# A change to a kernel

A Trainium2 kernel in raw Bass. Each change is traced through the code before it is run; then its result is given, and at the end why.

## The inputs

From the reference program:

~~~python
D_MODEL = 1024
BATCH = 1
SEQ = 256
DEPTH = 1
SSD_HEADS = 16
SSD_HEAD_DIM = 64
SSD_INNER = SSD_HEADS * SSD_HEAD_DIM
SSD_GROUPS = 2
SSD_STATE = 128
SSD_CONV = 4
SSD_CHUNK = 128
CONV_CH = SSD_INNER + 2 * SSD_GROUPS * SSD_STATE
SB_HEADS = 8
SB_HEAD_DIM = 64
SB_INNER = SB_HEADS * SB_HEAD_DIM
SB_BLOCK = 128
N_BRANCH = 2
MEM_LEN = 256
XA_HEADS = 4
XA_HEAD_DIM = 128
XA_INNER = XA_HEADS * XA_HEAD_DIM
N_EXPERTS = 32
TOP_K = 4
D_FF = D_MODEL
SWIGLU_LIMIT = 7.0
SWIGLU_ALPHA = 1.702
MOE_BLOCK = 256
EPS = 1e-6
SPLIT_Z = SSD_INNER
SPLIT_XBC = SPLIT_Z + CONV_CH
SPLIT_DT = SPLIT_XBC + SSD_HEADS
SPLIT_Q = SPLIT_DT + SB_INNER
SPLIT_K = SPLIT_Q + SB_INNER
SPLIT_V = SPLIT_K + SB_INNER
N_IN = SPLIT_V + N_BRANCH * D_MODEL
kernel_name = "hybrid_ssd_stickbreak_moe_block"
~~~

The reference program's inputs, by name, type and shape:

~~~text
x: float32 [1, 256, 1024]
mem: float32 [1, 256, 1024]
g_mix: float32 [1, 1024]
w_in: float32 [1, 1024, 6160]
conv_w: float32 [1, 4, 1536]
conv_b: float32 [1, 1536]
dt_bias: float32 [1, 16]
a_log: float32 [1, 16]
d_skip: float32 [1, 16]
g_ssd: float32 [1, 1024]
w_ssd_out: float32 [1, 1024, 1024]
w_sb_out: float32 [1, 512, 1024]
w_out: float32 [1, 1024, 1024]
g_xattn: float32 [1, 1024]
g_mem: float32 [1, 1024]
w_xq: float32 [1, 1024, 512]
w_xkv: float32 [1, 1024, 1024]
w_xo: float32 [1, 512, 1024]
g_moe: float32 [1, 1024]
w_router: float32 [1, 1024, 32]
b_router: float32 [1, 32]
w_gu: float32 [1, 32, 1024, 2048]
b_gu: float32 [1, 32, 2048]
w_down: float32 [1, 32, 1024, 1024]
b_down: float32 [1, 32, 1024]
g_final: float32 [1024]
~~~

## The kernel

This version passes the check below. Parts that the changes do not touch are left out, as marked.

~~~python
from contextlib import ExitStack
import numpy as np
import concourse.bass as bass
from concourse import mybir
F32 = mybir.dt.float32
F32R = mybir.dt.float32r
BF16 = mybir.dt.bfloat16
U32 = mybir.dt.uint32
I32 = mybir.dt.int32
ALU = mybir.AluOpType
ACT = mybir.ActivationFunctionType
AX = mybir.AxisListType
P = 128
D = 1024
T = 256
TB = T // P
KD = D // P
EPS = 1e-6
H_SSD, PD, NST, GRP = 16, 64, 128, 2
# ... lines 20 to 23 left out
H_XA, DX = 4, 128
NE, TOPK, FF = 32, 4, 1024
# ... lines 26 to 32 left out
RING = 12
CH = 2048
SW = 512
# ... lines 36 to 42 left out
PAIRS = 10
OLD_PAIRS = 8
GU_PR = KD // 2
EXP_PR = GU_PR + FF // P // 4
# ... lines 47 to 63 left out
for _n, _s in enumerate(STRIPES):
    FIRST.setdefault(_s[0], _n)
CHUNKS = [(n, c) for n, st in enumerate(STRIPES) for c in range(st[3] // 4)]
CHUNKS.remove((FIRST["xv"], 1))
CHUNKS.insert(CHUNKS.index((FIRST["xq"], 1)) + 1, (FIRST["xv"], 1))
CHUNK_AT = {c: i for i, c in enumerate(CHUNKS)}
FRONT_CH = len(CHUNKS)
EMPTIED = sorted(range(len(STRIPES)), key=lambda n: CHUNK_AT[(n, STRIPES[n][3] // 4 - 1)])
def emptied(n):
    if STRIPES[n][0] == "xbc":
        return "conv", 4 * (n + 1)
    before = EMPTIED[:EMPTIED.index(n) + 1]
    return STRIPES[n][5], sum(STRIPES[i][5] == STRIPES[n][5] and STRIPES[i][0] != "xbc" for i in before)
def products_done(n):
    return CHUNK_AT[(n, STRIPES[n][3] // 4 - 1)] + 1
SPLIT = 3
KT = 4
RING_SPLIT = RING - 2 * SPLIT - 1
LO_DVE = 2
LAST_RAW = FRONT_CH - RING_SPLIT
X_SLOT, HALF_SLOT = RING_SPLIT, RING_SPLIT + 1
def slot(m):
    return m % RING_SPLIT
def filled(m):
    return 16 * sum(slot(i) == slot(m) for i in range(m + 1))
LO_HALF = KT // 2
def lo_tile(m, k):
    if m == 0:
        return ("dve", k + 1) if k < LO_HALF else ("pool", k - LO_HALF + 1)
    if m < LO_DVE:
        return "dve", KT * m - LO_HALF + k + 1
    return "pool", LO_HALF + KT * (m - LO_DVE) + k + 1
def lo_counts(m):
    return dict(lo_tile(m, k) for k in range(KT))
def lo_count(m):
    return lo_tile(m, KT - 1)
def hi_count(m, k):
# ... lines 101 to 115 stand in the diff
def dn_at(n, c):
# ... lines 117 to 129 stand in the diff
XLO = {TR_MERGED: (2, 4)}
K_BANK = (5, 7, 4, 6)
SQUARED = {"x": 1, "y": 5, "mem": 7, "h1": 8, "h2": 10, "final0": 11, "final1": 12}
ROW_MIX, ROW_XATTN, ROW_MEM, ROW_SSD = 0, KD, 2 * KD, 3 * KD
ROW_CW = 4 * KD
ROW_CB = ROW_CW + CONV * NCB
ROWS = ROW_CB + NCB
def build(nc, x, mem, g_mix, w_in, conv_w, conv_b, dt_bias, a_log, d_skip, g_ssd, w_ssd_out,
          w_sb_out, w_out, g_xattn, g_mem, w_xq, w_xkv, w_xo, g_moe, w_router, b_router,
          w_gu, b_gu, w_down, b_down, g_final, out):
    mats = {"w_in": w_in[0], "w_xkv": w_xkv[0], "w_ssd_out": w_ssd_out[0], "w_sb_out": w_sb_out[0],
            "w_out": w_out[0], "w_xq": w_xq[0], "w_xo": w_xo[0]}
    ctx = ExitStack()
    with ctx:
        def sb(name, shape, dt=F32):
            return ctx.enter_context(nc.sbuf_tensor(name, shape, dt))
        def sem(name):
            return ctx.enter_context(nc.semaphore(name))
        def aligned():
            return -(-nc.sbuf_base // 32) * 32
        aligned_of = {}
        ring_at = aligned()
        ring = sb("ring", [P, RING, CH])
        h_at = aligned()
        h = sb("h", [P, TB, D])
        nT_at = aligned()
        nT = sb("nT", [P, KD, T])
        once = nc.alloc_sbuf_tensor_at("once", [P, 2, CH], F32, offset=h_at)
        xT_hi = nc.alloc_sbuf_tensor_at("xT_hi", [P, KD, T], F32R, offset=ring_at + RING_SPLIT * CH * 4)
        xT_lo = nc.alloc_sbuf_tensor_at("xT_lo", [P, KD, T], F32R, offset=nT_at)
# ... lines 160 to 170 stand in the diff
        kv = sb("kv", [P, CH])
        small = sb("small", [P, CH])
# ... lines 173 to 185 stand in the diff
        u_strict = sb("u_strict", [P, P])
        front_tri = sb("front_tri", [P, 4, P])
        nones, u_incl, l_strict, nl_incl = (front_tri[:, i, :] for i in range(4))
        identx = sb("identx", [P, TABW])
        iota_s = sb("iota_s", [P, SLOTS])
        iota_e = sb("iota_e", [P, NE])
        wr = sb("wr", [P, KD, NE])
        gmoe = sb("gmoe", [P, KD])
        head_rows = sb("head_rows", [P, 3, H_SSD])
        brt = sb("brt", [P, NE])
        ss = sb("ss", [P, 16])
        mhalf = sb("mhalf", [P, 4])
        lg = sb("lg", [P, TB, NE])
        top8 = sb("top8", [P, TB, 8])
        idx8 = sb("idx8", [P, TB, 8], U32)
        idxf = sb("idxf", [P, TB, TOPK])
        g4 = sb("g4", [P, TB, TOPK])
        rsm = sb("rsm", [P, 8])
        xas = sb("xas", [P, 3, 2 * H_XA])
        mask = sb("mask", [P, TB, NE])
        gate_d = sb("gate_d", [P, TB, NE])
        gateT = sb("gateT", [2 * NE, TB, P])
        cnt_f = sb("cnt_f", [P, 1])
        cnt_i = sb("cnt_i", [P, 1], I32)
        w_dt = nc.alloc_sbuf_tensor_at("w_dt", [P, KD, H_SSD], F32, offset=aligned_of["xs"])
        w_dt_hi, w_dt_lo = (nc.alloc_sbuf_tensor_at(f"w_dt_{part}", [P, KD, H_SSD], F32R,
                                                    offset=aligned_of["junk"] + i * KD * H_SSD * 4)
                            for i, part in enumerate(("hi", "lo")))
        mem_lo = nc.alloc_sbuf_tensor_at("mem_lo", [P, KD, T], F32R, offset=aligned_of["xs"])
        mem_hi = nc.alloc_sbuf_tensor_at("mem_hi", [P, KD, T], F32R, offset=kv_at)
        sb_hi = nc.alloc_sbuf_tensor_at("sb_hi", [P, SB_IN // P, T], F32R, offset=aligned_of["qT"])
        sb_lo = nc.alloc_sbuf_tensor_at("sb_lo", [P, SB_IN // P, T], F32R, offset=aligned_of["scr"])
        o_hi, o_lo = (nc.alloc_sbuf_tensor_at(f"o_{name}", [P, H_XA, T], F32R,
                                              offset=aligned_of["scr"] + i * H_XA * T * 4)
                      for i, name in enumerate(("hi", "lo")))
        kT = kv[:, 0:D].rearrange("p (c t) -> p c t", t=T)
        v = kv[:, D:].rearrange("p (b d) -> p b d", b=TB)
# ... lines 223 to 228 left out
        z = xbuf[:, 0:TB * D].rearrange("p (b d) -> p b d", b=TB)
        xw = xbuf[:, TB * D:TB * D + D]
        merged = z
        xdt = xn
        memx = xn
        xkT = xn[:, 0, :].rearrange("p (c t) -> p c t", t=T)
        xv = xn[:, 1, :].rearrange("p (b d) -> p b d", b=TB)
        dfac = scr[:, 0:2, :]
        efac = scr[:, 2:4, :]
        s0 = scr[:, 0:2, :]
        dtT = scr[0:H_SSD, 2, 0:T]
        gfac = scr2
        SBC = 3 * P
        xcf = xcT[:].rearrange("p c t -> p (c t)")
        sp = [xcf[:, 768 * i:768 * (i + 1)].rearrange("p (a b) -> p a b", a=2) for i in range(2)]
        wsb = [xcf[:, 768 * (2 + i):768 * (3 + i)].rearrange("p (a b) -> p a b", a=2) for i in range(2)]
        xqT = kT
        hn2 = xn
        prob = xbuf[:, 0:TB * D].rearrange("p (u m) -> p u m", m=T)
        probT = small[:].rearrange("p (h m t) -> p h m t", h=H_XA, m=TB)
        rankx, gatex = (junk_t[:, i * TB * TABW:(i + 1) * TB * TABW].rearrange("p (b e) -> p b e", b=TB)
                        for i in range(2))
        bgu = front_tri[:].rearrange("p a b -> p (a b)")
        bdn = h[:, 0, 0:SW]
        gfin = h[:, 1, :]
        xgT = [xs[:].rearrange("p b d -> p (b d)").rearrange("p (k s) -> p k s", k=KD),
               nT]
        gl = xbuf[:, 0:512]
        ul = xbuf[:, 512:1024]
        sg = xbuf[:, 1024:1536]
        actv = xbuf[:, 1536:2048]
        actT = xbuf[:, 2048:2560].rearrange("p (c s) -> p c s", c=4)
        yb = xbuf[:, 2560:3072]
        onehot = scr[:, 0, :].rearrange("p (b e s) -> p b e s", b=TB, e=GE)
        gatehot = scr[:, 1:3, :].rearrange("p b (e u s) -> p b e u s", e=GE, u=2)
        oh4 = scr[:, 2, 0:TB * TOPK * NE].rearrange("p (b j e) -> p b j e", b=TB, j=TOPK)
        ohg = xbuf[:, 2048:2048 + TB * TOPK * NE].rearrange("p (b j e) -> p b j e", b=TB, j=TOPK)
# ... lines 266 to 288 stand in the diff
        x_in, prm_in, dtw_in, mem_in, late_in, moe_in, gf_in = map(
            sem, ("x_in", "prm_in", "dtw_in", "mem_in", "late_in", "moe_in", "gf_in"))
        slot_full = [sem(f"slot_full{i}") for i in range(RING_SPLIT)]
        pair_full = [sem(f"pair_full{i}") for i in range(PAIRS)]
        over_full = [sem(f"over_full{i}") for i in range(OLD_PAIRS)]
        chunk_used = sem("chunk_used")
        consts = sem("consts")
        sq_done = sem("sq_done")
        rstd, mean_sq = sem("rstd"), sem("mean_sq")
        hi_ready, xhi_ready, xlo_ready = sem("hi_ready"), sem("xhi_ready"), sem("xlo_ready")
        lo_ready = {"dve": sem("lo_ready_dve"), "pool": sem("lo_ready_pool")}
        normed, normed_act, sq_dve = sem("normed"), sem("normed_act"), sem("sq_dve")
        tr_done, tr_out = sem("tr_done"), sem("tr_out")
        x_hi, x_hi_dve, x_lo, y_hi, y_lo, m_hi, m_lo, h_hi, h_lo = map(
            sem, ("x_hi", "x_hi_dve", "x_lo", "y_hi", "y_lo", "m_hi", "m_lo", "h_hi", "h_lo"))
        table_in = sem("table_in")
        pt_done, pcol_ready = sem("pt_done"), sem("pcol_ready")
        tap_out, conv_done, silu_done = sem("tap_out"), sem("conv_done"), sem("silu_done")
        stripe_out = {"act": sem("stripe_out_act"), "dve": sem("stripe_out_dve"), "conv": conv_done}
        dt_hi, dt_lo, dt_chan, dt_taken = map(sem, ("dt_hi", "dt_lo", "dt_chan", "dt_taken"))
        dt_proj, dt_raw, dt_exp, dt_log, a_ready, da_ready = map(
            sem, ("dt_proj", "dt_raw", "dt_exp", "dt_log", "a_ready", "da_ready"))
        cs_done, cs_exp, cb_done, cbm_ready = map(sem, ("cs_done", "cs_exp", "cb_done", "cbm_ready"))
        xs_tr, xs_out, xdt_ready = sem("xs_tr"), sem("xs_out"), sem("xdt_ready")
        d_ready, seg_done, e_ready, g_ready, ydiag = map(
            sem, ("d_ready", "seg_done", "e_ready", "g_ready", "ydiag"))
        y_taken = sem("y_taken")
        xw_ready, st_done, st_out, yoff_done, yoff_taken = map(
            sem, ("xw_ready", "st_done", "st_out", "yoff_done", "yoff_taken"))
        silu_z, gate_sig, y_full = sem("silu_z"), sem("gate_sig"), sem("y_full")
        sb_lg, sb_exp, sb_log, sb_sp, sb_acc, sb_min, sb_w, sb_wm, sb_o, sb_out = map(
            sem, ("sb_lg", "sb_exp", "sb_log", "sb_sp", "sb_acc", "sb_min", "sb_w", "sb_wm", "sb_o", "sb_out"))
        xa_lg, xa_max, xa_exp, xa_prob, xa_tr, xa_trout, xa_o, xa_oout, xa_olo = map(
            sem, ("xa_lg", "xa_max", "xa_exp", "xa_prob", "xa_tr", "xa_trout", "xa_o", "xa_oout", "xa_olo"))
        xq_half, xq_out, xa_trout_dve, xo_half, h2_added, h2_act, h2_dve, wr_ready = map(
            sem, ("xq_half", "xq_out", "xa_trout_dve", "xo_half", "h2_added", "h2_act", "h2_dve", "wr_ready"))
        rt_done, rt_max, rt_exp, rt_mask, rk_done, rk_ready, gt_out = map(
            sem, ("rt_done", "rt_max", "rt_exp", "rt_mask", "rk_done", "rk_ready", "gt_out"))
        hot_ready, gathered, gather_out = sem("hot_ready"), sem("gathered"), sem("gather_out")
        gl_ready, gu_read, sg_ready, act_ready = map(
            sem, ("gl_ready", "gu_read", "sg_ready", "act_ready"))
        ht_done, ht_out, at_done, at_out, yb_ready, comb_done, y_done, yb_last, up_ready, \
            gatehot_made, sel_ready = map(
            sem, ("ht_done", "ht_out", "at_done", "at_out", "yb_ready", "comb_done", "y_done",
                  "yb_last", "up_ready", "gatehot_made",
                  "sel_ready"))
        dve_step, act_step = sem("dve_step"), sem("act_step")
        out_sem, out_ready = sem("out_sem"), sem("out_ready")
        tail_full, seeded, bdn_in, once_in = sem("tail_full"), sem("seeded"), sem("bdn_in"), sem("once_in")
        block = ctx.enter_context(nc.Block())
        def low_part(eng, ops, name, m, tiles=range(KT)):
            eng.wait_ge(slot_full[slot(m)], filled(m))
            for k in tiles:
                eng.wait_ge(hi_ready, hi_count(m, k))
                c = slice(k * SW, (k + 1) * SW)
                ops.tensor_tensor(w_lo[:, m % SPLIT, c], ring_slot(m)[:, c], w_hi[:, m % SPLIT, c],
                                  ALU.subtract).then_inc(lo_ready[name], 1)
        def overflow_cond(eng):
            eng.wait_ge(rk_ready, 2)
# ... lines 348 to 356 stand in the diff
                if tail is None:
                    sp_.dma_start(dst, src).then_inc(full, 16)
                else:
# ... lines 360 to 381 stand in the diff
                sp_.dma_start(prow[row:row + n, :], vec[0].rearrange("(k p) -> k p", p=P)).then_inc(prm_in, 16)
            sp_.dma_start(prow[ROW_CW:ROW_CB, :],
                          conv_w[0].rearrange("j (k p) -> (j k) p", p=P)).then_inc(prm_in, 16)
            for m, (n, c) in enumerate(CHUNKS):
                _, mat, col, _, _, _ = STRIPES[n]
                if m >= RING_SPLIT:
                    for eng, count in lo_counts(m - RING_SPLIT).items():
                        sp_.wait_ge(lo_ready[eng], count)
                src = mats[mat][c * 4 * P:(c + 1) * 4 * P, col:col + SW]
                sp_.dma_start(ring_slot(m).rearrange("p (k n) -> p k n", k=4),
                              src.rearrange("(k p) n -> p k n", p=P)).then_inc(slot_full[slot(m)], 16)
                if m == RING_SPLIT - 1:
                    sp_.dma_start(w_dt[:], w_in[0, :, COL_DT:COL_Q].rearrange("(k p) n -> p k n", p=P)
                                  ).then_inc(dtw_in, 16)
# ... lines 396 to 437 stand in the diff
                        sp_.dma_start(bdn[quadrant(half), :], b_down[0, :, half * SW:(half + 1) * SW]
                                      ).then_inc(bdn_in, 16)
                    sp_.dma_start(gfin, g_final.partition_broadcast(P)).then_inc(gf_in, 16)
                for c in range(DN_PR):
                    if n >= 2:
                        m = dn_at(n - 1, c)
                        pair_free(m)
                        fetch_down(main_pair(m), n - 1, c, main_full(m),
                                   tail_full if m == MAIN_PR - 1 else None)
            def overflow_pairs(it, g):
                for j in range(BODY):
                    for c in range(EXP_PR):
                        m = j * EXP_PR + c
                        sp_.wait_ge(chunk_used, it * STEP_PR + (FRONT_CH + MAIN_PR + m - OLD_PAIRS + 1))
                        w, full = pair_home(m % OLD_PAIRS), over_full[m % OLD_PAIRS]
                        if c < GU_PR:
                            fetch_gate_up(w, g * BODY + j, c, full)
                        else:
                            fetch_down(w, g * BODY + j, c - GU_PR, full)
            with sp_.If(overflow_cond(sp_)):
                sp_.wait_ge(chunk_used, FRONT_CH + MAIN_PR)
                with sp_.Fori(0, NPASS - 1) as p_:
                    with sp_.Fori(0, NIT) as g:
                        overflow_pairs(p_ * NIT + g, g)
            for b in range(TB):
                sp_.wait_ge(out_ready, b + 1)
                sp_.dma_start(out[0, b * P:(b + 1) * P, :], xn[:, b, :]).then_inc(out_sem, 16)
            sp_.wait_ge(out_sem, 16 * TB)
        @block.gpsimd
        def _(pool):
            def root(name, c0, cols, width, dve_sums=0):
                pool.wait_ge(sq_done, SQUARED[name])
                if dve_sums:
                    pool.wait_ge(sq_dve, dve_sums)
                s = ss[:, c0:c0 + cols]
                nc.gpsimd.tensor_scalar(s, s, 1.0 / width, EPS, ALU.mult, ALU.add).then_inc(mean_sq, 1)
# ... lines 474 to 477 left out
            nc.gpsimd.memset(ident[:], 0.0).then_inc(consts, 1)
# ... lines 479 to 482 left out
            nc.gpsimd.affine_select(out=ident[:], in_=ident[:], compare_op=ALU.not_equal, fill=1.0, base=0,
                                    pattern=[[-1, P]], channel_multiplier=1).then_inc(consts, 1)
            for dst, src, pat, cm, op in ((u_incl, ones, 1, -1, ALU.is_ge), (u_strict, ones, 1, -1, ALU.is_gt),
                                          (l_strict, ones, -1, 1, ALU.is_gt), (nl_incl, nones, -1, 1, ALU.is_ge)):
                nc.gpsimd.affine_select(out=dst[:], in_=src[:], compare_op=op, fill=0.0, base=0,
# ... lines 488 to 496 left out
            pool.wait_ge(late_in, 48)
            nc.gpsimd.tensor_tensor(wr[:], wr[:], gmoe[:].unsqueeze(2).broadcast_to([P, KD, NE]),
                                    ALU.mult).then_inc(wr_ready, 1)
            pool.wait_ge(wr_ready, 1)
            for i in range(4):
                one = ident[quadrant(i), quadrant(i)]
# ... lines 503 to 517 left out
            for m in range(38, FRONT_CH):
# ... lines 519 to 524 left out
        def _(pe):
            mm = nc.tensor.matmul
            xT, memT2, sbT2, oT2 = (xT_hi, xT_lo), (mem_hi, mem_lo), (sb_hi, sb_lo), (o_hi, o_lo)
            def stripe(n, src, parts=(0, 1), tr=None, tiles=None, blocks=range(TB)):
                _, _, _, kt, layout, _ = STRIPES[n]
                b0 = 2 * (n % 2)
                if n >= 2 and parts[0] == 0 and blocks[0] == 0:
                    eng, count = emptied(n - 2)
                    pe.wait_ge(stripe_out[eng], count)
                if tr is not None and parts[0] == 0:
                    pe.wait_ge(xlo_ready, XLO[tr][0])
                for c in parts if kt > 4 else (0,):
                    if tr is not None and c:
                        pe.wait_ge(xlo_ready, XLO[tr][1])
                    if layout == "channel":
                        channel_products(n, src, c, b0, tiles)
                    else:
                        token_products(n, src, c, b0, tiles, blocks)
            def low_tile(m, k):
                eng, count = lo_tile(m, k)
                pe.wait_ge(lo_ready[eng], count)
            def pairs(m, src):
                hi, lo = (w[:, m % SPLIT, :].rearrange("p (k n) -> p k n", k=4) for w in (w_hi, w_lo))
                return [(hi, src[0]), (lo, src[0]), (hi, src[1])]
            def channel_products(n, src, c, b0, tiles):
                passes = pairs(CHUNK_AT[(n, c)], src)
# ... lines 551 to 567 left out
            def first_products(c, b0, passes):
                m = CHUNK_AT[(0, c)]
                for q in (0, 2, 1):
                    w, a = passes[q]
                    for k in range(4):
# ... lines 573 to 576 left out
                        elif q == 2:
# ... lines 578 to 586 left out
            def head_products(n, b, passes):
                for q, (w, a) in enumerate(passes):
                    if b == 0 and q == 2:
                        pe.wait_ge(xa_olo, 2)
                    for k in range(4):
# ... lines 592 to 595 left out
                        elif b == 0 and q == 0:
# ... lines 597 to 600 left out
            def token_products(n, src, c, b0, tiles, blocks=range(TB)):
                passes = pairs(CHUNK_AT[(n, c)], src)
# ... lines 603 to 617 left out
                elif n == FIRST["xo"] + 1:
                    i.then_inc(xo_half, 1)
            def transposes(n, src):
                for half in range(2):
                    for b in range(TB):
                        if half == 0:
                            pe.wait_ge(normed, NORMED[n])
                        for k in range(4):
                            i = nc.tensor.transpose(ps[:, 4 + 2 * b + half, k * P:(k + 1) * P],
                                                    src[:, b, (4 * half + k) * P:(4 * half + k + 1) * P], ident[:])
                        i.then_inc(tr_done, 1)
            def pair_transposes(src, quarters):
                for j in quarters:
                    for k in (2 * j, 2 * j + 1):
                        for b in range(TB):
                            i = nc.tensor.transpose(ps[:, K_BANK[j], k % 2 * T + b * P:k % 2 * T + (b + 1) * P],
                                                    src[:, b, k * P:(k + 1) * P], ident[:])
                    i.then_inc(tr_done, 1)
            def ones_products(times, bank=2):
                for _ in range(times):
                    mm(ps[:, bank, 0:P], ones[:], ones[:], start=True, stop=True)
# ... lines 639 to 642 left out
            nc.tensor.transpose(ps[:, 3, 0:ROWS], prow, ident[0:ROWS, 0:ROWS]).then_inc(pt_done, 1)
# ... lines 644 to 659 left out
            for b in range(TB):
                i = nc.tensor.transpose(ps[:, 4, b * H_SSD:(b + 1) * H_SSD], dtT[:, b * P:(b + 1) * P],
                                        ident[0:H_SSD, 0:H_SSD])
# ... lines 663 to 675 left out
            def xs_transposes(half):
                if half:
                    pe.wait_ge(xs_out, 2)
                for b in range(TB):
                    for k in range(4):
                        i = nc.tensor.transpose(ps[:, 6 + b, k * P:(k + 1) * P],
                                                xcT[:, 4 * half + k, b * P:(b + 1) * P], ident[:])
# ... lines 683 to 687 left out
            for g in range(GRP):
                i = nc.tensor.transpose(ps[:, 4, g * P:(g + 1) * P], xcT[:, 8 + g, 0:P], ident[:])
# ... lines 690 to 736 left out
            def sb_logits(i):
# ... lines 738 to 740 left out
                elif i == 1:
# ... lines 742 to 812 left out
            stripe(FIRST["out"], xT, tr=TR_MERGED)
            stripe(FIRST["out"] + 1, xT, parts=(0,), tr=TR_MERGED)
            pe.wait_ge(stripe_out["dve"], emptied(FIRST["out"])[1])
            pair_transposes(h, (0, 1))
            stripe(FIRST["out"] + 1, xT, parts=(1,), tr=TR_MERGED)
            stripe(FIRST["xv"], memT2, parts=(0,))
            pe.wait_ge(stripe_out["dve"], emptied(FIRST["out"] + 1)[1])
            pair_transposes(h, (2, 3))
            stripe(FIRST["xq"], xT, tiles=h_lo)
            for hd in range(H_XA):
                if hd == 0:
                    pe.wait_ge(xq_out, 1)
                elif hd == 2:
                    pe.wait_ge(stripe_out["act"], emptied(FIRST["xq"])[1])
                for b in range(TB):
                    i = mm(ps[:, 4 + hd, b * T:(b + 1) * T], xqT[:, hd, b * P:(b + 1) * P], xkT[:, hd, :],
                           start=True, stop=True)
                i.then_inc(xa_lg, 1)
            stripe(FIRST["xv"], memT2, parts=(1,))
            for hd in range(H_XA):
                pe.wait_ge(xa_prob, hd + 1)
                for mb in range(TB):
                    for b in range(TB):
                        i = nc.tensor.transpose(ps[:, 4 + hd, mb * T + b * P:mb * T + (b + 1) * P],
                                                prob[:, 2 * hd + b, mb * P:(mb + 1) * P], ident[:])
                i.then_inc(xa_tr, 1)
            for hd in range(H_XA):
                if hd == 0:
                    pe.wait_ge(stripe_out["act"], emptied(FIRST["xv"])[1])
                pe.wait_ge(xa_trout_dve if hd < 2 else xa_trout, hd % 2 + 1)
                for mb in range(TB):
                    i = mm(ps[:, 4 + hd // 2, (hd % 2) * T:(hd % 2 + 1) * T], xv[:, mb, hd * DX:(hd + 1) * DX],
                           probT[:, hd, mb, :], start=(mb == 0), stop=(mb == TB - 1))
                if hd % 2:
                    i.then_inc(xa_o, 1)
            n = FIRST["xo"]
            stripe(n, oT2)
# ... lines 850 to 859 stand in the diff
                    i = mm(ps[:, 6 + b, 0:NE], nT[:, k, b * P:(b + 1) * P], wr[:, k, :],
                           start=(k == 0), stop=(k == KD - 1))
                return i
            pe.wait_ge(stripe_out["dve"], emptied(n)[1])
            h_transposes(0, 0, 4)
            h_transposes(0, 1, 5)
            token_products(n + 1, oT2, 0, 2 * ((n + 1) % 2), None, blocks=(1,))
            pe.wait_ge(wr_ready, 1)
            pe.wait_ge(h2_act, 1)
            router(0, 0)
            pe.wait_ge(h2_added, 1)
            pe.wait_ge(h2_dve, 1)
            h_transposes(1, 0, 5)
            router(0, 1)
            pe.wait_ge(h2_added, 2)
            h_transposes(1, 1, 4)
            pe.wait_ge(h2_act, 2)
            router(1, 0).then_inc(rt_done, 1)
            pe.wait_ge(h2_dve, 2)
            router(1, 1).then_inc(rt_done, 1)
            def bias(e):
                for i in range(4):
                    q, half = i // 2, i % 2
                    mm(ps[64 * half:64 * half + 64, 4 + q, :], sel[quadrant(i), e, :], bgu[quadrant(i), :],
                       start=True, stop=False, skip_group_check=True)
            ones_products(WARM[2], 4)
            pe.wait_ge(rt_mask, 2)
            mm(ps[:, 7, 0:NE], u_strict[:], mask[:, 0, :], start=True, stop=True)
            mm(ps[:, 7, NE:2 * NE], ones[:], mask[:, 0, :], start=True, stop=False)
            mm(ps[:, 7, NE:2 * NE], u_strict[:], mask[:, 1, :], start=False, stop=True).then_inc(rk_done, 1)
            pe.wait_ge(moe_in, 64)
            pe.wait_ge(sel_ready, 1)
            bias(0)
            def gather(k0, bank=7):
                for k in range(2):
                    for b in range(TB):
                        i = mm(ps[:, bank, k * T:(k + 1) * T], hn2[:, b, (k0 + k) * P:(k0 + k + 1) * P],
                               onehot[:, b, :, :].rearrange("p e s -> p (e s)"), start=(b == 0), stop=(b == 1))
                i.then_inc(gathered, 1)
            def first_gather(k0):
# ... lines 900 to 902 left out
                elif k0 > 2:
                    pe.wait_ge(gather_out, k0 // 2 - 1)
                gather(k0, 7 - k0 // 2 % 2)
            def turn_gates():
# ... lines 907 to 910 left out
                for b in range(TB):
                    for half in range(2):
                        t = mm(ps[quadrant(half), 6, b * P:(b + 1) * P], gate_d[:, b, :], ident[:],
# ... lines 914 to 928 left out
            def gate_up(j, homes, with_gathers=False, between=None):
                xg = xgT[j // GE]
                for k in range(KD):
                    if with_gathers and k % 2 == 0:
                        pe.wait_ge(gather_out, k // 2 + 1)
                    if k % 2 == 0:
                        full, count, gu = homes(k // 2)
                        pe.wait_ge(full, count)
# ... lines 937 to 949 left out
            def down(homes, tail=False):
                for k in range(FF // P):
                    if k % 4 == 0:
                        full, count, w = homes(k // 4)
                        pe.wait_ge(full, count)
# ... lines 955 to 964 left out
            def main_home(m):
                return main_full(m), pair_filled(m), main_pair(m)
            def turn_hot(j):
                for b in range(TB):
                    i = nc.tensor.transpose(ps[:, 6, b * P:(b + 1) * P],
                                            gatehot[:, b, j % GE].rearrange("p u s -> p (u s)"), ident[:])
                i.then_inc(ht_done, 1)
            def turn_act():
                for c in range(4):
                    i = nc.tensor.transpose(ps[:, 7, c * P:(c + 1) * P], actv[:, c * P:(c + 1) * P], ident[:])
# ... lines 975 to 981 left out
            for n in range(NE):
# ... lines 983 to 985 left out
                elif n % GE == 0:
                    pe.wait_ge(gather_out, n + GE)
                gate_up(n % BODY, lambda c, n=n: main_home(gu_at(n, c)), with_gathers=n == 0,
# ... lines 989 to 1000 left out
                down(lambda c, n=n: main_home(dn_at(n - 1, c)))
# ... lines 1002 to 1018 left out
                elif 4 <= n < NE - 1:
# ... lines 1020 to 1026 left out
            down(lambda c: main_home(dn_at(NE - 1, c)), tail=True)
            def overflow_experts(it):
                def over_home(m):
                    return (over_full[m % OLD_PAIRS],
                            it * (16 * STEP_PR // OLD_PAIRS) + 16 * (m // OLD_PAIRS + 1), pair_home(m % OLD_PAIRS))
                for j in range(BODY):
# ... lines 1033 to 1035 left out
                    gate_up(j, lambda c: over_home(j * EXP_PR + c))
# ... lines 1037 to 1051 left out
                    down(lambda c: over_home(j * EXP_PR + GU_PR + c))
# ... lines 1053 to 1063 left out
        def _(act):
            af = nc.scalar.activation
            count = [0]
            def step(ins):
                count[0] += 1
                ins.then_inc(act_step, 1)
                act.wait_ge(act_step, count[0])
            sq = [0]
            def squares(src, c0):
# ... lines 1073 to 1075 left out
                af(junk[:, 0:src.shape[1]], src, ACT.Square, accum_out=ss[:, c0:c0 + 1]).then_inc(sq_done, 1)
            split = [0]
            def splits_to(last):
                for m in range(split[0], min(last + 1, FRONT_CH)):
# ... lines 1080 to 1084 left out
            def normalise(dst, src, c0, rstds):
                act.wait_ge(rstd, rstds)
                af(dst[:, 0], src[:, 0], ACT.Copy, scale=ss[:, c0:c0 + 1]).then_inc(normed_act, 1)
            def empty(n, func=ACT.Copy, scale=1.0, ahead=True):
# ... lines 1089 to 1094 left out
                src = ps[:, b0:b0 + 2, :]
                if layout == "channel":
                    src = src.rearrange("p b (c t) -> p (b c) t", t=T)
# ... lines 1098 to 1102 left out
                return af(dst, src, func, scale=scale).then_inc(stripe_out["act"], 1)
# ... lines 1104 to 1131 left out
            for n in range(3):
# ... lines 1133 to 1135 left out
                for cb in range(4):
                    c = 4 * n + cb
                    src = ps[:, 2 * (n % 2) + cb // 2, (cb % 2) * T:(cb % 2 + 1) * T]
                    af(xcT[:, c, :], src, ACT.Identity, bias=pcol[:, ROW_CB + c:ROW_CB + c + 1],
# ... lines 1140 to 1185 left out
            def sb_softplus(pair):
# ... lines 1187 to 1194 left out
                count[0] += 2
                act.wait_ge(act_step, count[0])
                for i in pair:
                    af(sp[i % 2], sp[i % 2], ACT.Exp, scale=-1.0).then_inc(act_step, 1)
                count[0] += 2
                act.wait_ge(act_step, count[0])
# ... lines 1201 to 1271 left out
            def h2_copy(half, bank):
                act.wait_ge(tr_done, 4 * TR_H2 + 2 * half + 1)
                af(nT[:, 4 * half:4 * half + 4, 0:P], ps[:, bank, :].rearrange("p (k t) -> p k t", k=4),
# ... lines 1275 to 1283 left out
            for b in range(TB):
                af(paired(hn2)[:, b], pair_rows(h)[:, b], ACT.Copy, scale=ss[:, 10 + b:11 + b]).then_inc(normed_act, 1)
# ... lines 1286 to 1318 left out
        def _(dve):
            V = nc.vector
            count = [0]
            def step(ins):
                count[0] += 1
                ins.then_inc(dve_step, 1)
                dve.wait_ge(dve_step, count[0])
            def squares(dst, src, c0):
                V.tensor_tensor_reduce(out=dst[:, 1, :], in0=src[:, 1, :], in1=src[:, 1, :], scale=1.0, scalar=0.0,
                                       op0=ALU.mult, op1=ALU.add,
                                       accum_out=ss[:, c0 + 1:c0 + 2]).then_inc(sq_dve, 1)
            def normalise(dst, src, c0, blocks=(1,)):
                for b in blocks:
                    V.tensor_scalar(dst[:, b], src[:, b], ss[:, c0 + b:c0 + b + 1], None,
# ... lines 1333 to 1580 left out
            def h2_copy(half, bank):
                dve.wait_ge(tr_done, 4 * TR_H2 + 2 * half + 2)
                V.tensor_copy(nT[:, 4 * half:4 * half + 4, P:2 * P],
                              ps[:, bank, :].rearrange("p (k t) -> p k t", k=4)).then_inc(h2_dve, 1)
            def next_sel(col):
                V.tensor_copy(sel, identx[:, bass.ds(col, GE)].unsqueeze(2)
# ... lines 1587 to 1596 left out
            dve.wait_ge(late_in, 48)
# ... lines 1598 to 1614 left out
            def next_onehot(col, ins_sem):
                for b in range(TB):
                    i = V.tensor_tensor(onehot[:, b], iota_b,
                                        rankx[:, b, bass.ds(col, GE)].unsqueeze(2).broadcast_to([P, GE, SLOTS]),
# ... lines 1619 to 1621 left out
            def take_gathered(buf, k0, bank=7):
                g = gmoe[:, k0:k0 + 2].unsqueeze(2).broadcast_to([P, 2, T])
                V.tensor_tensor(buf[:, k0:k0 + 2, :], ps[:, bank, :].rearrange("p (k s) -> p k s", k=2), g,
# ... lines 1625 to 1643 left out
            def selections(gr, n):
                dve.wait_ge(hot_ready, gr + 1)
                for b in range(TB):
                    i = V.tensor_tensor(gatehot[:, b],
                                        onehot[:, b].unsqueeze(2).broadcast_to([P, GE, 2, SLOTS]),
                                        gatex[:, b, bass.ds(gr * GE, GE)].unsqueeze(2).unsqueeze(2)
# ... lines 1650 to 1671 left out
            for n in range(NE):
# ... lines 1673 to 1676 left out
                activations(n, FRONT_CH + gu_at(n, GU_PR))
# ... lines 1678 to 1682 left out
                elif n in (2, 3):
                    dve.wait_ge(gathered, 2 * n + 1)
                    take_gathered(xgT[1], GATHERED_IN[n][0])
                elif 4 <= n < NE - 1:
# ... lines 1687 to 1690 left out
                if n > 0:
                    take_down(FRONT_CH + dn_at(n - 1, DN_PR), n - 1 if n > 1 else None).then_inc(yb_ready, 1)
# ... lines 1693 to 1695 left out
            def overflow_experts(it):
                for j in range(BODY):
                    n = it * BODY + (NE + j)
                    take_down(it * STEP_PR + (FRONT_CH + MAIN_PR + j * EXP_PR), n - 1).then_inc(yb_ready, 1)
                    if j % GE == 0:
                        selections(it * 2 + (NIT * 2 + j // GE), n)
                    activations(n, it * STEP_PR + (FRONT_CH + MAIN_PR + j * EXP_PR + GU_PR))
# ... lines 1703 to 1706 left out
            with dve.If(overflow_cond(dve)):
# ... lines 1708 to 1712 left out
                dve.wait_ge(chunk_used, FRONT_CH + NPASS * NE * EXP_PR)
                dve.wait_ge(comb_done, NPASS * NE - 1)
            take_down(FRONT_CH + NE * EXP_PR, NE - 1).then_inc(yb_last, 1)
            whole = [ps[:, 2 * b:2 * b + 2, :].rearrange("p a d -> p (a d)") for b in range(TB)]
            dve.wait_ge(gf_in, 16)
            for b in range(TB):
                dve.wait_ge(rstd, 6 + b)
                V.scalar_tensor_tensor(out=xn[:, b, :], in0=whole[b], scalar=ss[:, 12 + b:13 + b], in1=gfin,
                                       op0=ALU.mult, op1=ALU.mult).then_inc(out_ready, 1)
_INS = ["x", "mem", "g_mix", "w_in", "conv_w", "conv_b", "dt_bias", "a_log", "d_skip", "g_ssd", "w_ssd_out",
        "w_sb_out", "w_out", "g_xattn", "g_mem", "w_xq", "w_xkv", "w_xo", "g_moe", "w_router", "b_router",
        "w_gu", "b_gu", "w_down", "b_down", "g_final"]
# ... lines 1725 to 1737 left out
~~~

## The check

Each version is built for the chip and then run in the instruction-level simulator with its race detector on. The run must end, and the outputs must be finite and agree with the reference within bounds. A version can fail by a data race, a semaphore race, a deadlock, NaN or inf, wrong values, a read of memory that it has not written, or a refusal by the build. The simulator fills memory that was never written with NaN and refuses most reads of bytes that still belong to an earlier tile.

## Change 1, to the kernel above

~~~diff
--- before.py
+++ after.py
@@ -101,15 +101,15 @@
     return k + 1 if m == 0 else KT + m
 def halves_pair(m):
     return (HALF_SLOT + 2 * (m % SPLIT)) // 2
-KV_SMALL, GATES = RING // 2, RING // 2 + 1
-PAIR_ORDER = [GATES, 1, X_SLOT // 2, halves_pair(FRONT_CH - 3), KV_SMALL, 0,
-              halves_pair(FRONT_CH - 2), halves_pair(FRONT_CH - 1)]
+QUADS = 5
+RING_QUADS = RING // 4
+KV_QUAD, SPARE_QUAD = RING_QUADS, RING_QUADS + 1
+QUAD_ORDER = [KV_QUAD, 0, 1, 2, SPARE_QUAD]
 STEP_PR = BODY * EXP_PR
 assert (LAST_RAW % RING_SPLIT, RING_SPLIT, X_SLOT) == (2, 5, 5)
 assert STEP_PR % OLD_PAIRS == 0
-assert sorted(PAIR_ORDER) == list(range(OLD_PAIRS)) and PAIR_ORDER[0] == GATES
+assert PAIRS == 2 * QUADS and halves_pair(FRONT_CH - 3) == 3 and halves_pair(FRONT_CH - 1) == 5
 DN_PR = EXP_PR - GU_PR
-SPARE_PR, XCQ_PR = OLD_PAIRS, OLD_PAIRS + 1
 MAIN_PR = NE * EXP_PR
 def gu_at(n, c):
     return c if n == 0 else n * EXP_PR - DN_PR + c
@@ -117,13 +117,24 @@
     return (n + 1) * EXP_PR - DN_PR + GU_PR + c if n < NE - 1 else MAIN_PR - DN_PR + c
 ONCE = PAIRS
 GATHERED_IN = {n: (4 * (n - 2), 4 * (n - 2) + 2) if n in (2, 3) else (2 * (n % GE),) for n in range(2, NE - 1)}
-def turn(m):
-    return m if m < ONCE else m - 1
+DOWN_QUAD = dn_at(0, 0) // 2 % (EXP_PR // 2)
+EARLY = [(0, 3), (1, 0), (1, 1), (0, 2), (0, 0), (1, 2), (1, 3)]
+HALVED = 5 * QUADS
+LAST_WHOLE = MAIN_PR // 2 - 1 - 4
+def home(m):
+    return 2 * (m // 2 % QUADS) + (0 if m == ONCE + 1 else m % 2)
+def whole(quad):
+    return HALVED <= quad <= LAST_WHOLE and quad % (EXP_PR // 2) != DOWN_QUAD
+def pair_sem(m):
+    return home(m) - home(m) % 2 if whole(m // 2) else home(m)
 def pair_filled(m):
-    return 16 if m == ONCE else 16 * (turn(m) // PAIRS + 1)
+    if m == ONCE:
+        return 16
+    return 16 * sum(i != ONCE and pair_sem(i) == pair_sem(m) and not (whole(i // 2) and i % 2)
+                    for i in range(m + 1 if not whole(m // 2) else m - m % 2 + 1))
 def last_user(m):
-    r = turn(m) - PAIRS
-    return r if r < ONCE else r + 1
+    return max(i for i in range(m - m % 2) if i != ONCE and (home(i) == home(m) or whole(m // 2) and
+                                                               home(i) // 2 == home(m) // 2))
 TR_X, TR_Y, TR_MEM, TR_MERGED, TR_H1, TR_H2 = range(6)
 NORMED = [1, 3, 5, 7]
 WARM = (18, 8, 10)
@@ -160,11 +171,13 @@
         w_parts = nc.alloc_sbuf_tensor_at("w_parts", [P, SPLIT, 2, CH], F32R, offset=ring_at + HALF_SLOT * CH * 4)
         w_hi, w_lo = w_parts[:, :, 0, :], w_parts[:, :, 1, :]
         xbuf = sb("xbuf", [P, 3072])
+        spare_at = aligned()
+        spare = sb("spare", [P, 2, CH])
         xcT_at = aligned()
         xcT = sb("xcT", [P, NCB, T])
         aligned_of["qT"] = aligned()
         qT = sb("qT", [P, H_SB // 2, T])
-        xcq = nc.alloc_sbuf_tensor_at("xcq", [P, 2, CH], F32, offset=xcT_at)
+        spare_quad = nc.alloc_sbuf_tensor_at("spare_quad", [P, 4, CH], F32, offset=spare_at)
         aligned_of["xs"] = aligned()
         xs = sb("xs", [P, TB, D])
         kv_at = aligned()
@@ -173,13 +186,11 @@
         gates_at = aligned()
         gates = sb("gates", [P, TB, 2 * D])
         xn = sb("xn", [P, TB, D])
-        kv_small = nc.alloc_sbuf_tensor_at("kv_small", [P, 2, CH], F32, offset=kv_at)
-        gates_pair = nc.alloc_sbuf_tensor_at("gates_pair", [P, 2, CH], F32, offset=gates_at)
+        kv_quad = nc.alloc_sbuf_tensor_at("kv_quad", [P, 4, CH], F32, offset=kv_at)
         aligned_of["scr"] = aligned()
         scr = sb("scr", [P, 4, 512])
         aligned_of["junk"] = aligned()
         junk_t = sb("junk", [P, 2 * TB * TABW])
-        spare = sb("spare", [P, 2, CH])
         pcol = sb("pcol", [P, ROWS])
         ident = sb("ident", [P, P])
         ones = sb("ones", [P, P])
@@ -266,23 +277,21 @@
         hotT = scr[:, 3, 2 * P:4 * P].rearrange("p (b t) -> p b t", b=TB)
         sel = scr[:, 3, 0:GE * SLOTS].rearrange("p (e s) -> p e s", e=GE)
         def pair_rows(t):
-            return t[:].rearrange("p b (c q k) -> p b c k q", q=P, k=2)
+            return t[:].rearrange("p b (c q k) -> p b c k q", q=P, k=4)
         def paired(t):
-            return t[:].rearrange("p b (c k q) -> p b c k q", k=2, q=P)
+            return t[:].rearrange("p b (c k q) -> p b c k q", k=4, q=P)
         def ring_slot(m):
             return ring[:, slot(m), :]
+        def quad_home(q):
+            r = QUAD_ORDER[q]
+            return {KV_QUAD: kv_quad, SPARE_QUAD: spare_quad}[r][:, :, :] if r >= RING_QUADS else \
+                ring[:, 4 * r:4 * r + 4, :]
         def pair_home(q):
-            if q == SPARE_PR:
-                return spare[:, :, :]
-            if q == XCQ_PR:
-                return xcq[:, :, :]
-            r = PAIR_ORDER[q]
-            return ({KV_SMALL: kv_small, GATES: gates_pair}[r][:, :, :] if r >= RING // 2
-                    else ring[:, 2 * r:2 * r + 2, :])
+            return quad_home(q // 2)[:, 2 * (q % 2):2 * (q % 2) + 2, :]
         def main_pair(m):
-            return once[:, :, :] if m == ONCE else pair_home(turn(m) % PAIRS)
+            return once[:, :, :] if m == ONCE else pair_home(home(m))
         def main_full(m):
-            return once_in if m == ONCE else pair_full[turn(m) % PAIRS]
+            return once_in if m == ONCE else pair_full[pair_sem(m)]
         def quadrant(i):
             return slice(NE * i, NE * i + NE)
         ps = ctx.enter_context(nc.psum_tensor("ps", [P, 8, 512], F32))
@@ -348,9 +357,13 @@
             return eng.value_load(cnt_i[0:1, 0:1], min_val=0, max_val=T) > SLOTS
         @block.sync
         def _(sp_):
+            def gate_up_rows(e, quad):
+                src = w_gu[0, bass.ds(e, 1), quad * 4 * P:(quad + 1) * 4 * P, :]
+                return src.rearrange("e (p k) n -> p (e k) n", p=P)
             def fetch_gate_up(w, e, c, full):
-                src = w_gu[0, bass.ds(e, 1), c * 2 * P:(c + 1) * 2 * P, :]
-                sp_.dma_start(w, src.rearrange("e (p k) n -> p (e k) n", p=P)).then_inc(full, 16)
+                sp_.dma_start(w, gate_up_rows(e, c // 2)[:, 2 * (c % 2):2 * (c % 2) + 2, :]).then_inc(full, 16)
+            def fetch_quad(m, e, c):
+                sp_.dma_start(quad_home(m // 2 % QUADS), gate_up_rows(e, c // 2)).then_inc(main_full(m), 16)
             def fetch_down(w, e, c, full, tail=None):
                 src = w_down[0, bass.ds(e, 1), c * 4 * P:(c + 1) * 4 * P, :].rearrange("e (p k) n -> p (e k) n", p=P)
                 dst = w.rearrange("p a (k n) -> p (a k) n", k=2)
@@ -360,22 +373,23 @@
                     sp_.dma_start(dst[:, 0:2, :], src[:, 0:2, :]).then_inc(full, 16)
                     sp_.dma_start(dst[:, 2:4, :], src[:, 2:4, :]).then_inc(tail, 16)
             def first_free(q):
-                if PAIR_ORDER[q] in (0, 1):
-                    eng, count = lo_count(FRONT_CH - 1 if PAIR_ORDER[q] == 0 else LAST_RAW + 1)
+                r, late = QUAD_ORDER[q // 2], q % 2
+                if r == 0:
+                    eng, count = lo_count(LAST_RAW + 1 if late else FRONT_CH - 1)
                     sp_.wait_ge(lo_ready[eng], count)
-                elif PAIR_ORDER[q] == X_SLOT // 2:
+                elif r == 1 and not late:
                     eng, count = lo_count(LAST_RAW + 2)
                     sp_.wait_ge(lo_ready[eng], count)
                     sp_.wait_ge(chunk_used, products_done(FIRST["xq"]))
-                elif PAIR_ORDER[q] == KV_SMALL:
+                elif r == KV_QUAD and not late:
                     sp_.wait_ge(xa_lg, H_XA)
                     sp_.wait_ge(chunk_used, products_done(FIRST["xv"]))
                     sp_.wait_ge(xa_o, 2)
-                elif PAIR_ORDER[q] == GATES:
+                elif r == KV_QUAD:
                     sp_.wait_ge(stripe_out["dve"], emptied(FIRST["sb_out"] + 2)[1])
-                else:
+                elif r != SPARE_QUAD:
                     sp_.wait_ge(chunk_used, next(m for m in range(FRONT_CH - SPLIT, FRONT_CH)
-                                                 if PAIR_ORDER[q] == halves_pair(m)) + 1)
+                                                 if 2 * r + late == halves_pair(m)) + 1)
             sp_.dma_start(h[:], x[0].rearrange("(b p) d -> p b d", p=P)).then_inc(x_in, 16)
             for row, vec, n in ((ROW_MIX, g_mix, KD), (ROW_XATTN, g_xattn, KD), (ROW_MEM, g_mem, KD),
                                 (ROW_SSD, g_ssd, KD), (ROW_CB, conv_b, NCB)):
@@ -396,42 +410,50 @@
                     for i, vec in enumerate((dt_bias, a_log, d_skip)):
                         sp_.dma_start(head_rows[:, i, :], vec[0].partition_broadcast(P)).then_inc(dtw_in, 16)
                 if m == RING_SPLIT + 1:
-                    sp_.dma_start(wr[:].rearrange("p (c k) n -> p c k n", k=2),
-                                  w_router[0].rearrange("(c p k) n -> p c k n", p=P, k=2)).then_inc(late_in, 16)
-                    sp_.dma_start(gmoe[:].rearrange("p (c k) -> p c k", k=2),
-                                  g_moe[0].rearrange("(c p k) -> p c k", p=P, k=2)).then_inc(late_in, 16)
+                    sp_.dma_start(wr[:].rearrange("p (c k) n -> p c k n", k=4),
+                                  w_router[0].rearrange("(c p k) n -> p c k n", p=P, k=4)).then_inc(late_in, 16)
+                    sp_.dma_start(gmoe[:].rearrange("p (c k) -> p c k", k=4),
+                                  g_moe[0].rearrange("(c p k) -> p c k", p=P, k=4)).then_inc(late_in, 16)
                     sp_.dma_start(brt[:], b_router[0].partition_broadcast(P)).then_inc(late_in, 16)
                 if m == CHUNK_AT[(FIRST["gate"] + 3, 1)]:
                     sp_.wait_ge(ydiag, 8)
                     sp_.wait_ge(xw_ready, 1)
                     sp_.dma_start(memx[:], mem[0].rearrange("(b p) d -> p b d", p=P)).then_inc(mem_in, 16)
                 if m == CHUNK_AT[(FIRST["xk"], 0)]:
-                    fetch_down(pair_home(SPARE_PR), 0, 0, pair_full[SPARE_PR])
+                    fetch_down(main_pair(dn_at(0, 0)), 0, 0, main_full(dn_at(0, 0)))
                 if m == CHUNK_AT[(FIRST["xk"], 1)]:
                     sp_.wait_ge(sb_o, 4)
                     for i in range(4):
                         sp_.dma_start(bgu[quadrant(i), :], b_gu[0, :, i * SW:(i + 1) * SW]).then_inc(moe_in, 16)
                 if m == CHUNK_AT[(FIRST["xv"], 0)]:
                     sp_.wait_ge(chunk_used, products_done(FIRST["sb_out"] + 2))
-                    fetch_down(pair_home(XCQ_PR), 0, 1, pair_full[XCQ_PR])
+                    fetch_down(main_pair(dn_at(0, 1)), 0, 1, main_full(dn_at(0, 1)))
                 if m == CHUNK_AT[(FIRST["xq"], 0)]:
-                    first_free(PAIR_ORDER.index(GATES))
-                    fetch_gate_up(main_pair(0), 0, 0, main_full(0))
+                    first_free(1)
+                    fetch_gate_up(main_pair(1), 0, 1, main_full(1))
             def pair_free(m):
-                if m < OLD_PAIRS:
-                    first_free(m)
+                if m < dn_at(0, 0):
+                    first_free(home(m))
                 elif m == ONCE:
                     sp_.wait_ge(seeded, TB)
                     sp_.wait_ge(tr_done, 4 * TR_H2 + 4)
                     sp_.wait_ge(rt_done, TB)
                 else:
                     sp_.wait_ge(chunk_used, FRONT_CH + last_user(m) + 1)
-            for n in range(NE + 1):
+            for n, c in EARLY:
+                m = gu_at(n, c)
+                pair_free(m)
+                fetch_gate_up(main_pair(m), n, c, main_full(m))
+            for n in range(2, NE + 1):
                 for c in range(GU_PR):
-                    if n < NE and (n, c) != (0, 0):
+                    if n < NE:
                         m = gu_at(n, c)
-                        pair_free(m)
-                        fetch_gate_up(main_pair(m), n, c, main_full(m))
+                        if not whole(m // 2):
+                            pair_free(m)
+                            fetch_gate_up(main_pair(m), n, c, main_full(m))
+                        elif c % 2 == 0:
+                            pair_free(m)
+                            fetch_quad(m, n, c)
                 if n == 4:
                     sp_.wait_ge(chunk_used, FRONT_CH + ONCE + 1)
                     for half in range(2):
@@ -850,10 +872,8 @@
             pe.wait_ge(stripe_out[emptied(n - 1)[0]], emptied(n - 1)[1])
             token_products(n + 1, oT2, 0, 2 * ((n + 1) % 2), None, blocks=(0,))
             def h_transposes(half, b, bank):
-                for c in range(2):
-                    for k in range(2):
-                        i = nc.tensor.transpose(ps[:, bank, (2 * c + k) * P:(2 * c + k + 1) * P],
-                                                pair_rows(h)[:, b, 2 * half + c, k, :], ident[:])
+                for k in range(4):
+                    i = nc.tensor.transpose(ps[:, bank, k * P:(k + 1) * P], pair_rows(h)[:, b, half, k, :], ident[:])
                 i.then_inc(tr_done, 1)
             def router(half, b):
                 for k in range(4 * half, 4 * half + 4):
~~~

### Trace

1. Hunks in the diff's order.
 - Constants: `PAIR_ORDER` becomes `QUAD_ORDER`, with five homes of four CH rows; the assertion changes.
 - Helpers: `turn` goes; `home`, `whole`, `pair_sem`, `EARLY` and new `pair_filled` and `last_user` come in. These feed `pair_full` counts and `chunk_used` waits.
 - SBUF: `spare` moves from after `junk` to between `xbuf` and `xcT`; `spare_quad` and `kv_quad` replace `xcq`, `kv_small`, `gates_pair`.
 - Views: `pair_rows` and `paired` go from k=2 to k=4; `quad_home`, `pair_home`, `main_pair`, `main_full` change.
 - SP: `gate_up_rows`, `fetch_quad`, a rewritten `first_free`, the `wr` and `gmoe` loads, early fetches, main loop.
 - PE: `h_transposes`, banks 4 and 5.

2. Numbers. EXP_PR = 4 + 2 = 6, DN_PR = 2, MAIN_PR = 192. `gu_at(0)` is 0..3, `gu_at(1)` 4..7, `dn_at(0)` 8, 9, `gu_at(2)` 10..13, `dn_at(1)` 14, 15; the end is `gu_at(31)` 184..187, `dn_at(30)` 188, 189, `dn_at(31)` 190, 191. DOWN_QUAD = 4 % 3 = 1. HALVED = 25, LAST_WHOLE = 91. Gate quads of expert n are 3n-1 and 3n, so n = 9 (26, 27) to n = 30 (89, 90) are whole. Last downs, quads 94 and 95, exceed 91, so they stay halves.

3. Does the memory under the quads match? `kv` and `small` are 8192 bytes each and `gates` is 2·2048·4 = 16384, declared in sequence, so `kv_quad` (32768 bytes) covers exactly them. `spare` is 16384 bytes; NCB = 1536/128 = 12 gives `xcT` 12288, and `qT` is 4·256·4 = 4096. So `spare_quad` covers `spare`, then the bytes of the old `xcq`. All sizes are multiples of 32, so no gap appears. The total is the same, because `spare` only moved.

4. What followed `junk` was `spare`, and is now `pcol`. Could `w_dt_hi` and `w_dt_lo` overrun `junk` into `pcol`? They need 2·8·16·4 = 1024 bytes. `junk_t` holds 4·TABW floats. TABW's line is left out, but `gatex[:, b, bass.ds(gr * GE, GE)]` is called with `gr` = `it * 2 + (NIT * 2 + j // GE)`. The bias rows of 64 and `sel`'s 256 columns give SLOTS 64 and GE 4; two groups per body give BODY 8 and NIT 4. Three extra passes reach `gr` 31, thus column 127. TABW is at least 128 and `junk` at least 2048 bytes. No overrun.

5. First occupants. `home(m)` = m for m 0..9.
 - m=0: `kv`+`small`; m=1: `gates`.
 - m=2, 3: ring slots 0,1 and 2,3.
 - m=4: slots 4,5; m=5: slots 6,7.
 - m=6, 7: slots 8,9 and 10,11.
 - m=8: `spare`; m=9: `xcT`+`qT`.
 RING_SPLIT = 12-6-1 = 5, X_SLOT 5, `w_parts` at slots 6..11. LAST_RAW % 5 = 2, so LAST_RAW+1 is in slot 3, LAST_RAW+2 in slot 4, FRONT_CH-1 in slot 1.

6. Does `first_free` wait for the right releases? q=2 (r=0) waits `lo_count(FRONT_CH - 1)`: slots 0,1, correct. q=3 waits `lo_count(LAST_RAW + 1)`: slots 2,3, correct. q=4 waits LAST_RAW+2 and `products_done(FIRST["xq"])`: slot 4 and `xT_hi` in slot 5. q=5, 6, 7 look for `2 * r + late` = 3, 4, 5, which the assertion places at chunks FRONT_CH-3, -2, -1. q=0 waits `xa_lg`, xv products and `xa_o` 2, covering `xqT`, `mem_hi` and `probT`. q=1 waits the `stripe_out["dve"]` count formerly asked for `gates`. Every home carries the wait of the bytes it covers. m=8 and m=9 keep the positions and waits of the former SPARE and XCQ fetches over the same bytes.

7. Can EARLY's order block SP? The order is m = 3, 4, 5, 2, 0, 6, 7. PE runs xq, the logits, xv part 1 (chunk FRONT_CH-3), the xa products, then xo. None of these reads an expert weight, and all chunk DMAs are already issued. (0,1) is absent from EARLY because `fetch_gate_up(main_pair(1), 0, 1, main_full(1))` precedes it. All of m 0..9 are fetched once.

8. Later occupants. m=10 goes to `once`. m=11: `home` = 0, `last_user` = 0, waits FRONT_CH+1, filled 32 on semaphore 0. m=12: home 2, last user 2. m=20: home 0, range(20) gives 11, filled 48. m=21: home 1, last user 1, filled 32. These counts match the fetches that go to each semaphore. The n == 4 wait for FRONT_CH+11 comes after fetches to m=25, so PE can reach m=10.

9. Whole quads. m=52: quad 26, home 2, `last_user` is 43 (quad 21), so both halves are consumed. Semaphore 2 had m = 2, 12, 22, 32, 42; this fetch makes 6, so 96; m=53 also uses semaphore 2 and 96, through `range(m - m % 2 + 1)`. The loop issues only for c = 0 and 2, one increment of 16 each. Next in that home is down quad 31: m=62 counts 112 on semaphore 2; m=63 on semaphore 3 counts m = 3, 13, 23, 33, 43, 63, so 96, and semaphore 3 did get six fetches.

10. Question: m=62's DMA starts once m=52 is used, while PE may only then wait for m=53 on the same semaphore at 96. Could m=62's increments satisfy that wait falsely? The warning in the Trainium skill's DMA page concerns two DMAs in flight filling one count. Here `chunk_used` for m=52 follows PE's own wait for 96, so the quad's 16 are in before SP issues m=62. The second wait is already met. For m=63, `last_user` = 53 protects the upper half. A whole quad after halves takes the larger user, the odd one.

11. The end: m=184..187 are halves; m=191 keeps `tail_full`, and quad 95 is not whole. `MAIN_PR - 1` still selects it. For m=184 the home is 2·(92%5) = 4, and its previous quad, 87 (n = 29), is whole; `last_user` is 174, while m=185 takes 175. Both halves are covered.

12. Row order. The fetch puts row 512·quad + 4p + k at partition p, contraction block 4·quad + k; pair c takes k from 2·(c%2). `pair_rows` with k=4 gives h column 512·c + 4q + k, and `h_transposes` puts block k of `half` at `nT[4*half+k]` through `h2_copy`. `wr` and `gmoe` load "(c p k)" with k=4, and `paired(hn2)` writes column (4c+k)·128+q. All five agree. The ACT copy keeps three free dimensions, and `h_transposes` still issues four transposes and one increment into the same bank.

13. DMA operands: `fetch_quad` moves [P,4,2048] into [P,4,CH], 32 KiB runs per partition, far below the descriptor limit the Trainium skill gives. The slice [:, 2:4, :] after the rearrange is of the form that `fetch_down` already applies. `gmoe` and `wr` shapes match: 2·4 = 8 = KD.

14. Overflow: `pair_home(m % OLD_PAIRS)` gives homes 0..7, `kv_quad` and the ring, all drained at FRONT_CH + MAIN_PR; `over_full` and its counts are untouched. The module function `whole` and DVE's later list `whole` do not collide, since `pair_sem` resolves the module name.

15. Weighing. No fault was found. The riskiest new access is the whole-quad write at m=52, closed by `last_user` choosing 43, and next the shared semaphore of step 10, closed by PE's prior wait. What remains open is a use of a removed name in unprinted lines or a stricter semaphore rule in the detector. The forecast is a pass.

Verdict before the run: it passes the check (chance of passing: 85 in 100).

### Result

The version passed the check. It also gave the right result on a Trainium2 chip.

## Why change 1 passed

A near version failed with a semaphore race:

~~~text
SemaphoreRace: PE (I-4100) waits for semaphore $112 pair_full0 >= 96, which can be met by SP (I-278) (incremented it to 96) and also by SP (I-280) (incremented it to 112): on hardware the wait may pass after either.
~~~

From that version to this one:

~~~diff
--- before.py
+++ after.py
@@ -114,9 +114,9 @@
 def gu_at(n, c):
     return c if n == 0 else n * EXP_PR - DN_PR + c
-DOWN_QUAD = (EXP_PR + GU_PR) // 2 % 3
 def dn_at(n, c):
     return (n + 1) * EXP_PR - DN_PR + GU_PR + c if n < NE - 1 else MAIN_PR - DN_PR + c
 ONCE = PAIRS
 GATHERED_IN = {n: (4 * (n - 2), 4 * (n - 2) + 2) if n in (2, 3) else (2 * (n % GE),) for n in range(2, NE - 1)}
+DOWN_QUAD = dn_at(0, 0) // 2 % (EXP_PR // 2)
 EARLY = [(0, 3), (1, 0), (1, 1), (0, 2), (0, 0), (1, 2), (1, 3)]
 HALVED = 5 * QUADS
@@ -125,5 +125,5 @@
     return 2 * (m // 2 % QUADS) + (0 if m == ONCE + 1 else m % 2)
 def whole(quad):
-    return HALVED <= quad <= LAST_WHOLE and quad % 3 != DOWN_QUAD
+    return HALVED <= quad <= LAST_WHOLE and quad % (EXP_PR // 2) != DOWN_QUAD
 def pair_sem(m):
     return home(m) - home(m) % 2 if whole(m // 2) else home(m)
~~~

The likeliest break is one semaphore per whole quad: as counted here, it is sound only where one DMA fills the quad. `pair_sem` sends both halves to the even home when `whole(m // 2)` holds, and `pair_filled` then counts only the even half. Down quads are still fetched by two `fetch_down` calls, so `whole` must exclude them. `DOWN_QUAD = dn_at(0, 0) // 2 % (EXP_PR // 2)` does so: `dn_at(0, 0)` is 8, 8 // 2 = 4, 4 % 3 = 1, and every down quad through 91 is 1 mod 3.

The near version had `(EXP_PR + GU_PR) // 2 % 3` = 5 % 3 = 2. Quad 25 (m = 50, 51, expert 7's downs) is 1 mod 3 and at HALVED, so it counted as whole. Its home is 0; m = 0, 11, 20, 30, 40, 50 make six fills, 96. The fetch of m = 51 adds a seventh, 112. Only the wait from `pair_free(51)` stands between, and it asks for the same count as the one before m = 50 (`last_user` is 41 for both), so it orders nothing. That matches `pair_full0 >= 96`, met by I-278 (96) and I-280 (112); the message names only instructions, but the sixth and seventh increments of that semaphore are those of m = 50 and m = 51.

The deciding rule is the one behind the message: where DMAs of +16 each raise one semaphore and the wait is not already met, an increment that the wait did not count must be ordered after the wait or after the increments that the wait counted. The DMA page agrees: two DMAs in flight on one semaphore can pass a wait early. The near version on a chip: not run.

The trace in hindsight. The forecast was right. Step 2 decided it: DOWN_QUAD = 4 % 3 = 1, so the whole quads are only the gate quads 26, 27 to 89, 90. Step 9 recounts correctly: 96 for m = 52 and 53 from one increment, 112 for m = 62 and 96 for m = 63. The trace did not try quad 25, the first that a wrong residue would spoil, though step 2 settles it. Step 4 inferred SLOTS, GE, BODY, NIT and TABW from left-out lines, and step 7's chunk FRONT_CH-3 rests on the left-out stripe table. The pass settles step 15's two doubts for the checker: no removed name is left in use, and the detector accepts step 10's shared semaphore.

To carry over. When a change merges two DMA fills under one semaphore count, evaluate the predicate that selects merged fills at the first index it covers, and confirm that exactly one DMA increments that semaphore for each counted fill.
